# Sliding-window attention scores in the front stage: stacked query halves, doubled key rows, and a new order of tensor-engine work

A Trainium2 kernel in raw Bass, reviewed for correctness before it was run.

## The reference

~~~python
import jax, jax.numpy as jnp
from jax import lax
import numpy as np
D_MODEL = 1024
BATCH = 1
SEQ = 2048
DEPTH = 1
CHUNK = 64
N_MEM = 256
ROPE_THETA = 10000.0
EPS = 1e-6
NEG = -1e30
SWA_HEADS = 8
SWA_KV_HEADS = 2
SWA_GROUP = SWA_HEADS // SWA_KV_HEADS
SWA_HEAD_DIM = 64
SWA_WINDOW = 128
SWA_WIN_CHUNKS = SWA_WINDOW // CHUNK
MLA_HEADS = 4
MLA_Q_RANK = 192
MLA_KV_RANK = 128
MLA_NOPE_DIM = 64
MLA_ROPE_DIM = 32
MLA_QK_DIM = MLA_NOPE_DIM + MLA_ROPE_DIM
MLA_V_DIM = 64
MLA_QBLOCK = 128
MEM_HEADS = 4
MEM_HEAD_DIM = 64
COL_SWA_Q = SWA_HEADS * SWA_HEAD_DIM
COL_SWA_K = SWA_KV_HEADS * SWA_HEAD_DIM
COL_SWA_V = SWA_KV_HEADS * SWA_HEAD_DIM
COL_MLA_Q = MLA_Q_RANK
COL_MLA_KV = MLA_KV_RANK
COL_MLA_KR = MLA_ROPE_DIM
COL_MEM_Q = MEM_HEADS * MEM_HEAD_DIM
COL_SIZES = (COL_SWA_Q, COL_SWA_K, COL_SWA_V, COL_MLA_Q, COL_MLA_KV, COL_MLA_KR, COL_MEM_Q)
D_IN = sum(COL_SIZES)
SPLIT_POINTS = tuple(int(v) for v in np.cumsum(COL_SIZES)[:-1])
MIX_WIDTH = SWA_HEADS * SWA_HEAD_DIM + MLA_HEADS * MLA_V_DIM + MEM_HEADS * MEM_HEAD_DIM
D_FF = 4 * D_MODEL
kernel_name = "hybrid_swa_mla_memxattn_block"
def rms_norm(x, g):
    xf = x.astype(jnp.float32)
    y = xf * lax.rsqrt(jnp.mean(xf * xf, axis=-1, keepdims=True) + EPS)
    return (y * g.astype(jnp.float32)).astype(x.dtype)
def rope_tables(seq, dim):
    inv = 1.0 / (ROPE_THETA ** (jnp.arange(0, dim, 2, dtype=jnp.float32) / dim))
    ang = jnp.arange(seq, dtype=jnp.float32)[:, None] * inv[None, :]
    return jnp.cos(ang), jnp.sin(ang)
def apply_rope(x, cos, sin):
    d2 = x.shape[-1] // 2
    x1, x2 = x[..., :d2], x[..., d2:]
    c = cos[None, :, None, :]
    s = sin[None, :, None, :]
    return jnp.concatenate([x1 * c - x2 * s, x2 * c + x1 * s], axis=-1).astype(x.dtype)
def swa_sink_attention(q, k, v, sinks):
    B, S = q.shape[0], q.shape[1]
    nC = S // CHUNK
    W = SWA_WIN_CHUNKS
    qc = q.reshape(B, nC, CHUNK, SWA_KV_HEADS, SWA_GROUP, SWA_HEAD_DIM)
    pad = ((0, 0), ((W - 1) * CHUNK, 0), (0, 0), (0, 0))
    kp = jnp.pad(k, pad).reshape(B, nC + W - 1, CHUNK, SWA_KV_HEADS, SWA_HEAD_DIM)
    vp = jnp.pad(v, pad).reshape(B, nC + W - 1, CHUNK, SWA_KV_HEADS, SWA_HEAD_DIM)
    kb = jnp.concatenate([kp[:, j:j + nC] for j in range(W)], axis=2)
    vb = jnp.concatenate([vp[:, j:j + nC] for j in range(W)], axis=2)
    s = jnp.einsum('bnqhgd,bnkhd->bnhgqk', qc, kb).astype(jnp.float32) * (SWA_HEAD_DIM ** -0.5)
    key_chunk = jnp.arange(nC)[:, None] - (W - 1) + jnp.arange(W * CHUNK)[None, :] // CHUNK
    valid = (key_chunk >= 0)[None, :, None, None, None, :]
    s = jnp.where(valid, s, NEG)
    sink = sinks.astype(jnp.float32).reshape(SWA_KV_HEADS, SWA_GROUP)[None, None, :, :, None, None]
    m = jnp.maximum(jnp.max(s, axis=-1, keepdims=True), sink)
    p = jnp.exp(s - m)
    denom = jnp.sum(p, axis=-1, keepdims=True) + jnp.exp(sink - m)
    o = jnp.einsum('bnhgqk,bnkhd->bnqhgd', (p / denom).astype(v.dtype), vb)
    return o.reshape(B, S, SWA_HEADS * SWA_HEAD_DIM)
def mla_attention(q, k, v):
    B, S = q.shape[0], q.shape[1]
    nQB = S // MLA_QBLOCK
    scale = MLA_QK_DIM ** -0.5
    key_chunk = jnp.arange(S) // CHUNK
    q_blocks = q.reshape(B, nQB, MLA_QBLOCK, MLA_HEADS, MLA_QK_DIM).transpose(1, 0, 2, 3, 4)
    q_chunks = (jnp.arange(S) // CHUNK).reshape(nQB, MLA_QBLOCK)
    def block(args):
        qb, qch = args
        s = jnp.einsum('bqhd,bkhd->bhqk', qb, k).astype(jnp.float32) * scale
        mask = key_chunk[None, :] <= qch[:, None]
        s = jnp.where(mask[None, None], s, NEG)
        p = jax.nn.softmax(s, axis=-1)
        return jnp.einsum('bhqk,bkhd->bqhd', p.astype(v.dtype), v)
    o = lax.map(block, (q_blocks, q_chunks))
    return o.transpose(1, 0, 2, 3, 4).reshape(B, S, MLA_HEADS * MLA_V_DIM)
def memory_attention(q, k, v):
    B, S = q.shape[0], q.shape[1]
    s = jnp.einsum('bqhd,bkhd->bhqk', q, k).astype(jnp.float32) * (MEM_HEAD_DIM ** -0.5)
    p = jax.nn.softmax(s, axis=-1)
    o = jnp.einsum('bhqk,bkhd->bqhd', p.astype(v.dtype), v)
    return o.reshape(B, S, MEM_HEADS * MEM_HEAD_DIM)
def setup_inputs(seed: int = 0) -> dict:
    key = jax.random.key(seed)
    ks = jax.random.split(key, 24)
    f32 = jnp.float32
    def w(k, shape, fan_in):
        return jax.random.normal(k, shape, f32) * (fan_in ** -0.5)
    def gain(k, shape):
        return 1.0 + 0.02 * jax.random.normal(k, shape, f32)
    L = DEPTH
    return {
        "x": jax.random.normal(ks[0], (BATCH, SEQ, D_MODEL), f32),
        "mem": jax.random.normal(ks[1], (BATCH, N_MEM, D_MODEL), f32),
        "g_attn": gain(ks[2], (L, D_MODEL)),
        "w_in": w(ks[3], (L, D_MODEL, D_IN), D_MODEL),
        "swa_q_norm": gain(ks[4], (L, SWA_HEAD_DIM)),
        "swa_k_norm": gain(ks[5], (L, SWA_HEAD_DIM)),
        "swa_sinks": 0.5 * jax.random.normal(ks[6], (L, SWA_HEADS), f32),
        "mla_q_a_norm": gain(ks[7], (L, MLA_Q_RANK)),
        "mla_w_uq": w(ks[8], (L, MLA_Q_RANK, MLA_HEADS * MLA_QK_DIM), MLA_Q_RANK),
        "mla_kv_a_norm": gain(ks[9], (L, MLA_KV_RANK)),
        "mla_w_ukv": w(ks[10], (L, MLA_KV_RANK, MLA_HEADS * (MLA_NOPE_DIM + MLA_V_DIM)), MLA_KV_RANK),
        "mla_q_norm": gain(ks[11], (L, MLA_QK_DIM)),
        "mla_k_norm": gain(ks[12], (L, MLA_QK_DIM)),
        "mem_norm": gain(ks[13], (L, D_MODEL)),
        "mem_w_kv": w(ks[14], (L, D_MODEL, 2 * MEM_HEADS * MEM_HEAD_DIM), D_MODEL),
        "mem_q_norm": gain(ks[15], (L, MEM_HEAD_DIM)),
        "mem_k_norm": gain(ks[16], (L, MEM_HEAD_DIM)),
        "w_o": w(ks[17], (L, MIX_WIDTH, D_MODEL), MIX_WIDTH),
        "g_ffn": gain(ks[18], (L, D_MODEL)),
        "w_ff1": w(ks[19], (L, D_MODEL, D_FF), D_MODEL),
        "w_ff2": w(ks[20], (L, D_FF, D_MODEL), D_FF),
    }
def reference(x, mem, g_attn, w_in, swa_q_norm, swa_k_norm, swa_sinks, mla_q_a_norm, mla_w_uq,
              mla_kv_a_norm, mla_w_ukv, mla_q_norm, mla_k_norm, mem_norm, mem_w_kv, mem_q_norm,
              mem_k_norm, w_o, g_ffn, w_ff1, w_ff2):
    B, S, _ = x.shape
    cos_a, sin_a = rope_tables(S, SWA_HEAD_DIM)
    cos_r, sin_r = rope_tables(S, MLA_ROPE_DIM)
    for l in range(DEPTH):
        h = rms_norm(x, g_attn[l])
        proj = h @ w_in[l]
        sq, sk, sv, mq_a, mkv_a, mk_r, memq = jnp.split(proj, SPLIT_POINTS, axis=-1)
        qa = rms_norm(sq.reshape(B, S, SWA_HEADS, SWA_HEAD_DIM), swa_q_norm[l])
        ka = rms_norm(sk.reshape(B, S, SWA_KV_HEADS, SWA_HEAD_DIM), swa_k_norm[l])
        va = sv.reshape(B, S, SWA_KV_HEADS, SWA_HEAD_DIM)
        qa = apply_rope(qa, cos_a, sin_a)
        ka = apply_rope(ka, cos_a, sin_a)
        out_a = swa_sink_attention(qa, ka, va, swa_sinks[l])
        qb = (rms_norm(mq_a, mla_q_a_norm[l]) @ mla_w_uq[l]).reshape(B, S, MLA_HEADS, MLA_QK_DIM)
        kv = (rms_norm(mkv_a, mla_kv_a_norm[l]) @ mla_w_ukv[l]).reshape(
            B, S, MLA_HEADS, MLA_NOPE_DIM + MLA_V_DIM)
        k_nope, vb = kv[..., :MLA_NOPE_DIM], kv[..., MLA_NOPE_DIM:]
        k_rope = jnp.broadcast_to(mk_r[:, :, None, :], (B, S, MLA_HEADS, MLA_ROPE_DIM))
        kb = jnp.concatenate([k_nope, k_rope], axis=-1)
        qb = rms_norm(qb, mla_q_norm[l])
        kb = rms_norm(kb, mla_k_norm[l])
        qb = jnp.concatenate([qb[..., :MLA_NOPE_DIM],
                              apply_rope(qb[..., MLA_NOPE_DIM:], cos_r, sin_r)], axis=-1)
        kb = jnp.concatenate([kb[..., :MLA_NOPE_DIM],
                              apply_rope(kb[..., MLA_NOPE_DIM:], cos_r, sin_r)], axis=-1)
        out_b = mla_attention(qb, kb, vb)
        mkv = rms_norm(mem, mem_norm[l]) @ mem_w_kv[l]
        km, vm = jnp.split(mkv, 2, axis=-1)
        km = rms_norm(km.reshape(B, N_MEM, MEM_HEADS, MEM_HEAD_DIM), mem_k_norm[l])
        vm = vm.reshape(B, N_MEM, MEM_HEADS, MEM_HEAD_DIM)
        qm = rms_norm(memq.reshape(B, S, MEM_HEADS, MEM_HEAD_DIM), mem_q_norm[l])
        out_m = memory_attention(qm, km, vm)
        mixed = jnp.concatenate([out_a, out_b, out_m], axis=-1)
        x = x + mixed @ w_o[l]
        hf = rms_norm(x, g_ffn[l])
        x = x + jnp.square(jax.nn.relu(hf @ w_ff1[l])) @ w_ff2[l]
    return x
_drawn_inputs = setup_inputs
def setup_inputs(seed=0):
    import zlib
    import numpy as np
    out = dict(_drawn_inputs(seed))
    spreads = {}
    factors = {'g_attn': 8.0,
     'swa_q_norm': 8.0,
     'swa_k_norm': 8.0,
     'swa_sinks': 8.0,
     'mla_q_a_norm': 8.0,
     'mla_kv_a_norm': 8.0,
     'mla_q_norm': 8.0,
     'mla_k_norm': 8.0,
     'mem_norm': 8.0,
     'mem_q_norm': 8.0,
     'mem_k_norm': 8.0,
     'g_ffn': 9.482}
    for name, (base, spread) in spreads.items():
        noise = np.random.default_rng([zlib.crc32(name.encode()), seed]).standard_normal(out[name].shape)
        drawn = base * np.exp(spread * noise) if base else spread * noise
        out[name] = __import__('jax').numpy.asarray(drawn.astype(out[name].dtype))
    for name, factor in factors.items():
        out[name] = (out[name] * factor).astype(out[name].dtype)
    return out
~~~

## The kernel before

This version passed the check below.

Parts that the change does not touch are left out, as marked.

~~~python
from contextlib import ExitStack
import numpy as np
import concourse.bass as bass
from concourse import mybir
ALU = mybir.AluOpType
ACT = mybir.ActivationFunctionType
AX = mybir.AxisListType
F32 = mybir.dt.float32
F32R = mybir.dt.float32r
P = 128
SEQ, DM, FF = 2048, 1024, 4096
NMEM = 256
KD = DM // P
NT = SEQ // P
CHUNK = 64
EPS = 1e-6
THETA = 10000.0
SH, SKV, SD = 8, 2, 64
SG = SH // SKV
LH, LQR, LKR, LN, LR, LV = 4, 192, 128, 64, 32, 64
LD = LN + LR
MH, MD = 4, 64
C_K = SH * SD
C_V = C_K + SKV * SD
C_QA = C_V + SKV * SD
C_KVA = C_QA + LQR
C_KR = C_KVA + LKR
C_MQ = C_KR + LR
DIN = C_MQ + MH * MD
CUTS = [(0, C_K), (C_K, C_KVA), (C_KVA, DIN)]
HP = SH // 2
VW = 66
ROPE_W = 2 * SD
ROPE_L = 2 * LR
# ... lines 35 to 51 left out
ALONE = {}
def wait(eng, sem, value, alone=True):
    if not isinstance(value, int) or value > 0:
        eng.wait_ge(sem, value)
# ... lines 56 to 75 left out
def memory_keys_and_weights(nc, ctx, ident, A, S, W):
    with ExitStack() as c:
        def sb(name, shape, dt=F32):
            return c.enter_context(nc.sbuf_tensor("m_" + name, shape, dt))
        def ps(name, shape):
            return c.enter_context(nc.psum_tensor("m_" + name, shape, F32))
        def sem(name):
            return ctx.enter_context(nc.semaphore("m_" + name))
        NMT = NMEM // P
        KVW = 2 * MH * MD
# ... lines 86 to 126 left out
        with nc.Block() as block:
            @block.sync
            def _(sp):
# ... lines 130 to 146 left out
                sp.wait_ge(act, step(5, NMT - 1))
                sp.dma_start(S["k_mem"][0, 0:MD], k_hi[:, :, :].bitcast(F32)).then_inc(stored, 16)
                sp.wait_ge(k_lo_done, NMT)
                sp.dma_start(S["k_mem"][1, 0:MD], k_lo[:, :, :].bitcast(F32)).then_inc(stored, 16)
                sp.wait_ge(stored, 16 * 3)
            @block.gpsimd
# ... lines 153 to 164 left out
            def _(ac):
                def w_high(k):
                    ac.wait_ge(w_loaded[k // 2 % 2], 16 * (k // 4 + 1))
                    ac.activation(W["in_hi"][:, k, :], w_raw[k // 2 % 2][:, k % 2, :], ACT.Copy, scale=g_col[:, k:k + 1]).then_inc(w_hi_done, 1)
                ac.wait_ge(mem_loaded, 64)
                for b in range(NMT):
# ... lines 171 to 176 left out
                for b in range(NMT):
                    ac.wait_ge(pe_s, step(1, b))
                    ac.activation(xT_hi[b][:, :, :], pX[b][:, :, :], ACT.Copy).then_inc(act, 1)
                ac.wait_ge(g_col_loaded, 16)
                for k in range(4):
# ... lines 182 to 192 left out
                for b in range(NMT):
                    ac.wait_ge(pe_s, step(3, b))
                    ac.activation(k_hi[:, :, b * P:(b + 1) * P], pT[b][:, :, :], ACT.Copy).then_inc(act, 1)
            @block.vector
            def _(dve):
                def w_low(j):
                    for k in (2 * j, 2 * j + 1):
                        dve.wait_ge(w_hi_done, k + 1)
                        dve.scalar_tensor_tensor(out=W["in_lo"][:, k, :], in0=w_raw[j % 2][:, k % 2, :], scalar=g_col[:, k:k + 1],
                                                 in1=W["in_hi"][:, k, :].bitcast(F32), op0=ALU.mult, op1=ALU.subtract).then_inc(w_lo_done, 1)
                dve.wait_ge(mem_loaded, 64)
                dve.tensor_tensor(k_gain[:, 0, :], k_gain[:, 0, :], k_gain[:, 1, :], ALU.mult).then_inc(gain_made, 1)
# ... lines 205 to 211 left out
                for b in range(NMT):
                    dve.wait_ge(act, step(2, b))
                    dve.tensor_tensor(xT_lo[b][:, :, :], pX[b][:, :, :], xT_hi[b][:, :, :].bitcast(F32), ALU.subtract).then_inc(dve_s, 1)
                dve.wait_ge(g_col_loaded, 16)
                w_low(0)
# ... lines 217 to 241 left out
            def _(pe):
                pe.wait_ge(ident_made, 2)
                for b in range(NMT):
# ... lines 245 to 247 left out
                    ins.then_inc(pe_s, 1)
                pe.wait_ge(mw_lo_done, KD)
                for b in range(NMT):
                    pe.wait_ge(dve_s, step(2, b))
                    products(pe, pM[b][:, :], [(xT_hi[b][:, k, :], xT_lo[b][:, k, :], mw_hi[:, k, :], mw_lo[:, k, :])
                                               for k in range(KD)]).then_inc(pe_s, 1)
                for b in range(NMT):
                    pe.wait_ge(dve_s, step(5, b))
                    for h in range(MH):
                        ins = pe.transpose(pT[b][:, h, :], kn[b][:, h, :], ident[:, :])
                    ins.then_inc(pe_s, 1)
def products(pe, out, parts, st=None, first=True, last=True):
    n = len(parts) * 3
    j = 0
    for l_hi, l_lo, r_hi, r_lo in parts:
        for a, b in ((l_hi, r_hi), (l_hi, r_lo), (l_lo, r_hi)):
            ins = pe.matmul(out, a, b, start=(first and j == 0), stop=(last and j == n - 1))
            j += 1
    if st is not None:
        st.add(ins)
    return ins
def over_heads(ap, n):
    return ap.rearrange("p (a d) -> p a d", a=1).broadcast_to([ap.shape[0], n, ap.shape[1]])
def over_width(ap, d):
    return ap.rearrange("p (n a) -> p n a", a=1).broadcast_to([ap.shape[0], ap.shape[1], d])
def front(nc, ctx, ident, A, S, W):
    SCALE = float(SD) ** -0.5
    KEYS = 2 * CHUNK
    NB8 = 2 * HP
    B_PE, R_PE, C_PE, D_PE = 3, 3, 2, 2
    N_ACT, N_POOL, N_DVE = 6, 3, 12
    H_ACT, H_DVE = 4, 4
    L_ACT, L_POOL, L_DVE = 4, 3, 10
    W_DVE, V_POOL = 6, 4
    sems = []
    with ExitStack() as c:
        def sb(name, shape, dt=F32):
            return c.enter_context(nc.sbuf_tensor("p_" + name, shape, dt))
        def ps(name, shape):
            return c.enter_context(nc.psum_tensor("p_" + name, shape, F32))
        def sem(name):
            sems.append(nc.alloc_semaphore("p_" + name))
            return sems[-1]
        x = [sb(f"x{b}", [P, DM]) for b in range(2)]
        tab_s = [sb(f"tab_s{b}", [P, ROPE_W]) for b in range(2)]
        tab_l = [sb(f"tab_l{b}", [P, ROPE_L]) for b in range(2)]
        g_qk = sb("g_qk", [P, SH + SKV, SD])
# ... lines 295 to 312 left out
        turned = sb("turned", [P, SH + SKV, SD])
        mem_q = sb("mem_q", [P, MH, MD])
        lat = sb("lat", [P, 3, P])
        lat_hi = sb("lat_hi", [P, 3, P], F32R)
        lat_lo = sb("lat_lo", [P, 3, P], F32R)
        lq = sb("lq", [P, LH, LD])
        lkv = sb("lkv", [P, LH, LN + LV])
        sq_lq = sb("sq_lq", [P, LH, LD])
        sq_lk = sb("sq_lk", [P, LH, LN])
        lh = sb("lh", [P, 2, LH, LD])
        lturn = sb("lturn", [P, 2 * LH, LR])
        m_hi, m_lo = sb("m_hi", [MD, MH, P], F32R), sb("m_lo", [MD, MH, P], F32R)
        l_hi = [sb(f"l_hi{j}", [LD, LH, P], F32R) for j in range(2)]
        l_lo = [sb(f"l_lo{j}", [LD, LH, P], F32R) for j in range(2)]
        lv = sb("lv", [P, LH, 2, VW], F32R)
        q_hi = sb("q_hi", [SD, 2, SH, CHUNK], F32R)
        q_lo = sb("q_lo", [SD, 2, SH, CHUNK], F32R)
        k_hi = [sb(f"k_hi{b}", [SD, SKV, 3, CHUNK], F32R) for b in range(2)]
        k_lo = [sb(f"k_lo{b}", [SD, SKV, 3, CHUNK], F32R) for b in range(2)]
        v_own = [sb(f"v_own{b}", [P, 2, SKV * SD], F32R) for b in range(2)]
        v_mix = [sb(f"v_mix{b}", [P, 2, SKV * SD], F32R) for b in range(2)]
        sink_raw = sb("sink_raw", [P, SH])
        sink = sb("sink", [P, NB8])
        tops = sb("tops", [P, NB8])
        sums = sb("sums", [P, NB8])
        prob = sb("prob", [P, NB8, KEYS + 2])
        p_hi = sb("p_hi", [P, 2, SH * CHUNK], F32R)
        p_lo = sb("p_lo", [P, 2, SH * CHUNK], F32R)
        mo = [sb(f"mo{b}", [P, HP, P]) for b in range(2)]
        pP = [ps(f"pP{j}", [P, 512]) for j in range(2)]
        pG = ps("pG", [P, 1024])
        pB = ps("pB", [P, 512])
        pC = ps("pC", [P, 512])
# ... lines 346 to 371 left out
        def steps(eng, body, prepare=None):
# ... lines 373 to 379 left out
            for s in range(NT - 4, NT + 3):
                body(0, s)
        def first(t):
            return not t.reg and t.n == 0
        def next_of(t):
            return t.n + 1 if t.reg else min(t.n + 1, NT - 1)
        FILLS = 11
        UP = ((P, LH * LD), (LQR - P, LH * LD), (LKR, LH * (LN + LV)))
# ... lines 388 to 390 left out
        with nc.Block() as block:
            @block.sync
            def _(sp):
# ... lines 394 to 417 left out
                for h in range(SH + SKV):
                    gain = A["swa_q_norm"] if h < SH else A["swa_k_norm"]
                    sp.dma_start(g_qk[:, h, :], gain[0:1, :].broadcast_to([P, SD])).then_inc(gains_loaded, 16)
                sp.dma_start(sink_raw[:, :], A["swa_sinks"][0:1, :].broadcast_to([P, SH])).then_inc(sink_loaded, 16)
                for n in range(2):
                    load_tab_s(tile_at(0, n))
# ... lines 424 to 462 left out
            def _(pool):
                pool.memset(consts[:, 0:14], 1.0 / SD).then_inc(const_made, 1)
                wait(pool, const_made, 1)
                pool.memset(consts[:, 14:15], 1.0 / LQR).then_inc(const_made, 1)
                wait(pool, const_made, 2)
                pool.memset(consts[:, 15:16], 1.0 / LKR).then_inc(const_made, 1)
                wait(pool, const_made, 3)
                pool.memset(consts[:, 16:32], -0.5).then_inc(const_made, 1)
                wait(pool, const_made, 4)
                pool.memset(lat[:, 1, LQR - P:], 0.0).then_inc(const_made, 1)
                wait(pool, const_made, 5)
                pool.memset(k_hi[0][:, :, 2, :].bitcast(F32), 0.0).then_inc(const_made, 1)
                wait(pool, const_made, 6)
                pool.memset(k_lo[0][:, :, 2, :].bitcast(F32), 0.0).then_inc(const_made, 1)
                wait(pool, const_made, 7)
                pool.memset(v_mix[0][CHUNK:, :, :].bitcast(F32), 0.0).then_inc(const_made, 1)
                wait(pool, const_made, 8)
                pool.memset(prob[:, :, KEYS:], 0.0).then_inc(const_made, 1)
                for e in range(2):
                    wait(pool, const_made, 9 + e)
# ... lines 483 to 486 left out
                def body(i, s):
# ... lines 488 to 510 left out
                    if live(t, NT):
                        wait(pool, x_squared, t.n + 1)
                        pool.tensor_scalar(stat_x[t.b][:, 1:2], stat_x[t.b][:, 0:1], 1.0 / DM, EPS, ALU.mult, ALU.add).then_inc(x_rms, 1)
                        wait(pool, x_rms, t.n * 2 + 1)
                        wait(pool, n_act, (t.n - 1) * N_ACT)
                        pool.tensor_tensor(stat_x[t.b][:, 2:3], stat_x[t.b][:, 1:2], consts[:, 16:17], ALU.pow).then_inc(x_rms, 1)
                    t = tile_at(i, s - 2)
                    if live(t, NT):
                        wait(pool, w_dve, (t.n + 1) * W_DVE)
                        pool.tensor_tensor(prob[:, :, 0:KEYS], prob[:, :, 0:KEYS], over_width(sums[:, :], KEYS), ALU.mult).then_inc(scaled, 1)
                        wait(pool, lv_hi_done, t.n + 1)
                        wait(pool, l_act, t.n * L_ACT + 3)
# ... lines 523 to 535 left out
            def _(ac):
# ... lines 537 to 548 left out
                def keep(st, t, j):
                    a, z = CUTS[j]
                    src, by = pP[(t.b + j) % 2][:, 0:z - a], stat_x[t.b][:, 2:3]
                    wait(ac, projected, t.n * B_PE + j + 1)
                    st.add(ac.activation(proj[:, a:z], src, ACT.Copy, scale=by))
                    st.add(ac.activation(sq[:, a:z], src, ACT.Square, scale=by))
                def body(i, s):
                    t = tile_at(i, s - 2)
                    if live(t, NT):
                        st = Chain(ac, h_act, t.n, H_ACT)
                        wait(ac, r_turned, t.n * R_PE + 1)
                        wait(ac, up_made, t.n * C_PE)
                        st.add(ac.activation(lat_hi[:, :, :], pC[:, 0:3 * P].rearrange("p (a q) -> p a q", q=P), ACT.Copy))
                        wait(ac, r_turned, t.n * R_PE + 2)
                        wait(ac, scored, t.n)
                        st.add(ac.activation(q_hi[:, :, :, :].rearrange("d n h q -> d h n q"),
                                             pG[0:SD, :].rearrange("d (h n q) -> d h n q", h=SH, n=2), ACT.Copy))
                        wait(ac, r_turned, t.n * R_PE + 3)
                        src = pB[0:SD, 0:SKV * P].rearrange("d (g n q) -> d g n q", g=SKV, n=2)
                        st.add(ac.activation(k_hi[t.b][:, :, 0:2, :], src, ACT.Copy))
                        st.add(ac.activation(k_hi[1 - t.b][:, :, 2, :], src[:, :, 1, :], ACT.Copy))
                        st.end()
                    t = tile_at(i, s - 3)
                    if live(t, NT):
                        wait(ac, p_turned, t.n + 1)
                        wait(ac, weighed, t.n)
                        ac.activation(p_hi[:, :, :], pD[:, :].rearrange("p (n q) -> p n q", n=2), ACT.Copy).then_inc(p_hi_done, 1)
                    t0 = tile_at(i, s)
                    n0 = Chain(ac, n_act, t0.n, N_ACT)
                    if live(t0, NT):
                        if first(t0):
                            wait(ac, up_lo, 3)
                        wait(ac, n_dve, (t0.n - 1) * N_DVE + 7)
                        wait(ac, x_rms, (t0.n + 1) * 2)
                        keep(n0, t0, 0)
                    t = tile_at(i, s - 1)
# ... lines 585 to 593 left out
                    if live(t, NT):
                        st = Chain(ac, l_act, t.n, L_ACT)
                        wait(ac, up_made, t.n * C_PE + 1)
                        wait(ac, l_dve, (t.n - 1) * L_DVE + 6)
                        up_q = pB[:, 0:LH * LD].rearrange("p (h d) -> p h d", d=LD)
                        st.add(ac.activation(lq[:, :, :], up_q, ACT.Copy))
                        st.add(ac.activation(sq_lq[:, :, :], up_q, ACT.Square))
                        wait(ac, up_made, t.n * C_PE + 2)
                        wait(ac, lv_lo_done, t.n)
                        up_kv = pC[:, :].rearrange("p (h d) -> p h d", h=LH)
                        st.add(ac.activation(lkv[:, :, :], up_kv, ACT.Copy))
                        wait(ac, w_dve, t.n * W_DVE + 4)
                        ac.activation(prob[:, :, 0:KEYS + 1], prob[:, :, 0:KEYS + 1], ACT.Exp, scale=SCALE).then_inc(exp_done, 1)
                        wait(ac, lv_stored, 16 * t.n)
                        ac.activation(lv[:, :, 0, 0:LV], up_kv[:, :, LN:], ACT.Copy).then_inc(lv_hi_done, 1)
# ... lines 609 to 625 left out
                    if live(t0, NT):
                        wait(ac, v_split, t0.n * V_POOL)
                        wait(ac, lat_made, 2 * t0.n)
                        keep(n0, t0, 1)
                    t = tile_at(i, s + 1)
                    if live(t, NT):
                        wait(ac, x_turned, t.n + 1)
                        wait(ac, projected, (t.n - 1) * B_PE)
                        ac.activation(xT_hi[t.b][:, :, :], pG[:, :].rearrange("p (k q) -> p k q", q=P), ACT.Copy).then_inc(x_hi_done, 1)
                    t = tile_at(i, s - 1)
                    if live(t, NT):
                        wait(ac, m_turned, t.n + 1)
                        wait(ac, m_stored, 32 * t.n)
                        ac.activation(m_hi[:, :, :], pB[0:MD, :].rearrange("p (h q) -> p h q", q=P), ACT.Copy).then_inc(m_hi_done, 1)
                    t = tile_at(i, s - 3)
                    if live(t, NT):
# ... lines 642 to 645 left out
                    if live(t0, NT):
                        wait(ac, kr_kept, t0.n)
                        wait(ac, n_dve, (t0.n - 1) * N_DVE + 8)
                        keep(n0, t0, 2)
                        assert n0.k == 6
                steps(ac, body, prepare)
            @block.vector
            def _(dve):
                wait(dve, const_made, FILLS)
                def prepare():
                    wait(dve, g_up_loaded, 16 * 3)
                    for k, (r, w) in enumerate(UP):
                        wait(dve, up_hi, k + 1)
                        dve.scalar_tensor_tensor(out=up_los[k][0:r, :], in0=up_raw[k][0:r, :], scalar=g_up[0:r, k:k + 1],
                                                 in1=up_his[k][0:r, :].bitcast(F32), op0=ALU.mult, op1=ALU.subtract).then_inc(up_lo, 1)
                    wait(dve, gains_loaded, 16 * 12)
                    wait(dve, sink_made, 4)
                def body(i, s):
                    tn = tile_at(i, s - 1)
                    n = Chain(dve, n_dve, tn.n, N_DVE)
                    if live(tn, NT):
                        t = tn
                        wait(dve, n_act, (t.n + 1) * N_ACT)
                        wait(dve, lat_made, 2 * t.n)
                        n.add(dve.tensor_reduce(stat[:, 0:10], sq[:, 0:C_V].rearrange("p (h d) -> p h d", d=SD), AX.X, ALU.add))
                        n.add(dve.tensor_reduce(stat[:, 10:14], sq[:, C_MQ:].rearrange("p (h d) -> p h d", d=MD), AX.X, ALU.add))
                        n.add(dve.tensor_reduce(stat[:, 14:15], sq[:, C_QA:C_KVA], AX.X, ALU.add))
                        n.add(dve.tensor_reduce(stat[:, 15:16], sq[:, C_KVA:C_KR], AX.X, ALU.add))
                        n.link(dve.tensor_reduce(kr_sum[:, t.b:t.b + 1], sq[:, C_KR:C_MQ], AX.X, ALU.add))
                        n.link(dve.tensor_tensor(stat[:, :], stat[:, :], consts[:, 0:16], ALU.mult))
                    t = tile_at(i, s - 2)
                    if live(t, NT):
                        st = Chain(dve, h_dve, t.n, H_DVE)
                        wait(dve, h_act, t.n * H_ACT + 1)
                        st.add(dve.tensor_tensor(lat_lo[:, :, :], pC[:, 0:3 * P].rearrange("p (a q) -> p a q", q=P),
                                                 lat_hi[:, :, :].bitcast(F32), ALU.subtract))
                        wait(dve, h_act, t.n * H_ACT + 2)
                        st.add(dve.tensor_tensor(q_lo[:, :, :, :].rearrange("d n h q -> d h n q"),
                                                 pG[0:SD, :].rearrange("d (h n q) -> d h n q", h=SH, n=2),
                                                 q_hi[:, :, :, :].rearrange("d n h q -> d h n q").bitcast(F32), ALU.subtract))
                        wait(dve, h_act, t.n * H_ACT + 4)
                        src = pB[0:SD, 0:SKV * P].rearrange("d (g n q) -> d g n q", g=SKV, n=2)
                        st.add(dve.tensor_tensor(k_lo[t.b][:, :, 0:2, :], src, k_hi[t.b][:, :, 0:2, :].bitcast(F32), ALU.subtract))
                        st.add(dve.tensor_tensor(k_lo[1 - t.b][:, :, 2, :], src[:, :, 1, :], k_hi[1 - t.b][:, :, 2, :].bitcast(F32), ALU.subtract))
                        st.end()
                    t = tile_at(i, s - 3)
                    if live(t, NT):
                        wait(dve, p_hi_done, t.n + 1)
                        dve.tensor_tensor(p_lo[:, :, :], pD[:, :].rearrange("p (n q) -> p n q", n=2), p_hi[:, :, :].bitcast(F32),
                                          ALU.subtract).then_inc(p_lo_done, 1)
                    if live(tn, NT):
                        t = tn
                        wait(dve, n_pool, t.n * N_POOL + 2)
                        heads = proj[:, 0:C_V].rearrange("p (h d) -> p h d", d=SD)
                        wait(dve, r_turned, t.n * R_PE)
                        n.add(dve.tensor_tensor(nrm[:, :, :], heads, over_width(stat[:, 0:10], SD), ALU.mult))
                        wait(dve, m_turned, t.n)
                        n.add(dve.tensor_tensor(mem_q[:, :, :], proj[:, C_MQ:].rearrange("p (h d) -> p h d", d=MD),
                                                over_width(stat[:, 10:14], MD), ALU.mult))
                    tw = tile_at(i, s - 2)
                    w = Chain(dve, w_dve, tw.n, W_DVE)
                    if live(tw, NT):
                        t = tw
                        wait(dve, scored, t.n + 1)
                        src = pG[:, :].rearrange("p (b k) -> p b k", k=KEYS)
                        if first(t):
                            dve.tensor_reduce(tops[:, 0:HP], src[:, 0:HP, 0:CHUNK], AX.X, ALU.max).then_inc(first_tops, 1)
                            wait(dve, first_tops, 1)
                            w.add(dve.tensor_reduce(tops[:, HP:], src[:, HP:, :], AX.X, ALU.max))
# ... lines 715 to 747 left out
                    if live(tw, NT):
                        t = tw
                        wait(dve, exp_done, t.n + 1)
                        if first(t):
                            dve.memset(prob[:, 0:HP, CHUNK:KEYS], 0.0).then_inc(const_made, 1)
                            wait(dve, const_made, FILLS + 1)
                        wait(dve, scaled, t.n)
# ... lines 755 to 763 left out
                    if live(t, NT):
                        wait(dve, x_hi_done, t.n + 1)
                        dve.tensor_tensor(xT_lo[t.b][:, :, :], pG[:, :].rearrange("p (k q) -> p k q", q=P),
                                          xT_hi[t.b][:, :, :].bitcast(F32), ALU.subtract).then_inc(x_lo_done, 1)
                    if live(tn, NT):
                        t = tn
# ... lines 770 to 775 left out
                            wait(dve, l_hi_done, t.n * 2 + 1 + j)
                            dve.tensor_tensor(l_lo[j][:, :, :], src.rearrange("p (h q) -> p h q", q=P), l_hi[j][:, :, :].bitcast(F32),
                                              ALU.subtract).then_inc(l_lo_done, 1)
                    if live(tw, NT):
                        t = tw
                        wait(dve, l_pool, t.n * L_POOL + 2)
                        wait(dve, l_turned, t.n * D_PE)
                        wait(dve, kr_kept, t.n + 1)
                        l.add(dve.tensor_tensor(lh[:, 0, :, :], lq[:, :, :], over_width(stat_l[:, 0, :], LD), ALU.mult))
                        l.add(dve.tensor_tensor(lh[:, 1, :, 0:LN], lkv[:, :, 0:LN], over_width(stat_l[:, 1, :], LN), ALU.mult))
                        l.add(dve.tensor_tensor(lh[:, 1, :, LN:], over_heads(kr[:, t.b, :], LH),
                                                over_width(stat_l[:, 1, :], LR), ALU.mult))
                steps(dve, body, prepare)
            @block.tensor
            def _(pe):
                def cut(t, j):
                    a, z = CUTS[j]
                    prior = (t.n - 1) * N_ACT + 4 + 2 * j if j < 2 else t.n * N_ACT + 2
                    wait(pe, n_act, prior)
                    products(pe, pP[(t.b + j) % 2][:, 0:z - a],
                             [(xT_hi[t.b][:, k, :], xT_lo[t.b][:, k, :], W["in_hi"][:, k, a:z], W["in_lo"][:, k, a:z])
                              for k in range(KD)]).then_inc(projected, 1)
                def body(i, s):
                    t0 = tile_at(i, s)
                    if live(t0, NT):
                        wait(pe, x_lo_done, t0.n + 1)
                        cut(t0, 0)
                    t = tile_at(i, s - 2)
                    if live(t, NT):
                        wait(pe, h_dve, (t.n + 1) * H_DVE)
                        for n in range(2):
                            for hp in range(HP):
                                g = hp * 2 // SG
                                pick = slice(0, 3, 2) if n == 0 else slice(0, 2)
                                out = pG[:, (n * HP + hp) * KEYS:(n * HP + hp + 1) * KEYS].rearrange("p (a k) -> p a k", a=2)
                                lhs = [q[:, n, 2 * hp:2 * hp + 2, :].rearrange("d h q -> d (h q)") for q in (q_hi, q_lo)]
                                ins = products(pe, out, [(*lhs, k_hi[t.b][:, g, pick, :], k_lo[t.b][:, g, pick, :])])
                        ins.then_inc(scored, 1)
                        if first(t):
                            wait(pe, up_lo, 3)
                        r2 = LQR - P
                        products(pe, pB[:, 0:LH * LD],
                                 [(lat_hi[:, 0, :], lat_lo[:, 0, :], uq_hi[:, 0, :], uq_lo[:, 0, :]),
                                  (lat_hi[0:r2, 1, :], lat_lo[0:r2, 1, :], uq_hi[0:r2, 1, :], uq_lo[0:r2, 1, :])]).then_inc(up_made, 1)
                        products(pe, pC[:, :], [(lat_hi[:, 2, :], lat_lo[:, 2, :], ukv_hi[:, :], ukv_lo[:, :])]).then_inc(up_made, 1)
                    t = tile_at(i, s - 3)
                    if live(t, NT):
                        wait(pe, p_lo_done, t.n + 1)
                        wait(pe, v_split, (t.n + 1) * V_POOL)
                        for n in range(2):
                            v = (v_mix if n == 0 else v_own)[t.b]
                            for g in range(SKV):
                                cols, feat = slice(g * SG * CHUNK, (g + 1) * SG * CHUNK), slice(g * SD, (g + 1) * SD)
                                ins = products(pe, pD[0:SD, n * SH * CHUNK + cols.start:n * SH * CHUNK + cols.stop],
                                               [(v[:, 0, feat], v[:, 1, feat], p_hi[:, n, cols], p_lo[:, n, cols])])
                        ins.then_inc(weighed, 1)
                    if live(t0, NT):
                        cut(t0, 1)
                    t = tile_at(i, s + 1)
                    if live(t, NT):
# ... lines 836 to 887 left out
ROWS_BLK = 512
HD = DM // 2
HF = FF // 2
KH = KD // 2
UNITS = HF // P
NOPS = 7
# ... lines 894 to 897 left out
def attend_and_project(nc, ctx, ident, F, A, S):
    UQ = 512
    QT = UQ // P
    NU = SEQ // UQ
    CW = 512
    VD = 64
    LAG, GAP = 4, 4
    R32, RP, RS = 4, 5, 2
    RQ, RL = 5, 3
    KP, KR, VR = 3, 3, 4
    HC = DM // 2
    RX, RW = 4, 3
# ... lines 910 to 916 left out
    for u in range(NU):
        for hd in heads:
            n = QT * (u + 1) if hd["causal"] else NMEM // P
            U = len(units)
# ... lines 921 to 932 left out
    N, NUNITS = len(steps), len(units)
# ... lines 934 to 948 left out
    for n in reversed(range(len(chunks))):
        U = chunks[n][0]
# ... lines 951 to 953 left out
    for n in range(len(chunks)):
        U = chunks[n][0]
# ... lines 956 to 1000 left out
    NV = len(visits)
    visit_of = {x: v for v, x in enumerate(visits)}
    LOCAL = [v for v, x in enumerate(visits) if x[1] == 0]
# ... lines 1004 to 1037 left out
    with ExitStack() as c:
        def sb(name, shape, dt=F32):
            return c.enter_context(nc.sbuf_tensor(f"a_{name}", shape, dt))
        def ps(name, shape):
            return c.enter_context(nc.psum_tensor(f"a_{name}", shape, F32))
        sems = []
        def sem(name):
            sems.append(nc.alloc_semaphore(f"a_{name}"))
# ... lines 1046 to 1112 left out
        with nc.Block() as block:
            @block.sync
            def _(sp):
                with nc.allow_non_contiguous_dma(reason="one gain per feature"):
                    sp.dma_start(g_col[:, :], A["g_ffn"][0].rearrange("(k p) -> p k", p=P)).then_inc(g_loaded, 16)
                for s in slots:
                    for n in of("kp_load", s):
                        U, j, w = pieces[n]
                        hd, b = units[U]["hd"], n % KP
                        wait(sp, scored, chunk_last[n - KP] + 1 if n >= KP else 0)
                        sp.dma_start(kp_hi[1:hd["D"] + 1, b, 0:w].bitcast(F32), S[hd["k"]][0, 0:hd["D"], hd["h"], j * CW:j * CW + w]).then_inc(kp_loaded[b], 16)
                    for U in of("q_load", s):
                        hd, b = units[U]["hd"], U % RQ
                        D, c_ = hd["D"], cols(units[U]["u"])
                        wait(sp, qk_done, end_of(U - RQ) if U >= RQ else 0)
                        sp.dma_start(q_hi[1:D + 1, b, :].bitcast(F32), S[hd["q"]][0, 0:D, hd["h"], c_]).then_inc(q_loaded[b], 16)
                    for U in of("ql_load", s):
                        hd, b = units[U]["hd"], U % RL
                        D, c_ = hd["D"], cols(units[U]["u"])
                        wait(sp, qk_done, end_of(U - RL) if U >= RL else 0)
                        sp.dma_start(q_lo[1:D + 1, b, :].bitcast(F32), S[hd["q"]][1, 0:D, hd["h"], c_]).then_inc(ql_loaded[b], 16)
                    for n in of("k_load", s):
                        U, j, w = pieces[n]
# ... lines 1136 to 1167 left out
                    for t in of("h_store", s):
# ... lines 1169 to 1171 left out
                        if not e:
                            sp.dma_start(S["hop"][a, P1, :, :, rows], hT[0][:, 0:KH, :]).then_inc(h_stored[0], 16)
                            sp.dma_start(S["hop"][a, P2, :, :, rows], hT[0][:, KH:, :]).then_inc(h_stored[0], 16)
                        else:
                            sp.dma_start(S["hop"][a, P3, :, :, rows], hT[1][:, KH:, :]).then_inc(h_stored[1], 16)
                            for k, (j, src) in enumerate(((P7, tsum[:, 0, :, :]), (P5, hT[1][:, 0:KH, :]), (P6, tsum[:, 1, :, :]), (P4, tsum[:, 2, :, :]))):
                                sp.wait_ge(summed, t // 2 * 4 + k + 1)
                                sp.dma_start(S["hop"][a, j, :, :, rows], src).then_inc(t_stored, 16)
                    for j in of("t_load", s):
                        sp.wait_ge(pv_done, N)
# ... lines 1182 to 1195 left out
            def _(pool):
                pool.memset(q_hi[0:1, :, :].bitcast(F32), 0.0).then_inc(q_filled, 1)
                pool.memset(k_lo[0:1, :, :].bitcast(F32), 0.0).then_inc(q_filled, 1)
                pool.memset(q_lo[0:1, :, :].bitcast(F32), 0.0).then_inc(q_filled, 1)
                pool.memset(zeros[:, :], 0.0).then_inc(const_made, 1)
                pool.wait_ge(const_made, 1)
                pool.memset(half_[:, :], -0.5).then_inc(const_made, 1)
                pool.wait_ge(const_made, 2)
                for b in range(2):
                    pool.memset(srow[b][:, :], 1.0).then_inc(const_made, 1)
                    pool.wait_ge(const_made, 3 + b)
                pool.memset(pick[:, :, :], 0.0).then_inc(const_made, 1)
                pool.wait_ge(const_made, 5)
                for r in range(4):
                    pool.memset(pick[32 * r:32 * r + 1, r % 2, r // 2 * VD:(r // 2 + 1) * VD], 1.0).then_inc(const_made, 1)
                pool.wait_ge(const_made, 9)
                for s in slots:
# ... lines 1213 to 1238 left out
            def _(ac):
                ac.preload_act_table(ACT.Exp)
                ac.wait_ge(const_made, 9)
                for s in slots:
                    if 0 <= s < N:
# ... lines 1244 to 1249 left out
                        if d0 >= 0:
# ... lines 1251 to 1253 left out
                            ac.activation(dst[0:CHUNK, d0:], src[0:CHUNK, d0:], ACT.Exp, scale=scale)
                            ac.activation(dst[CHUNK:, d0 + CHUNK:], src[CHUNK:, d0 + CHUNK:], ACT.Exp, scale=scale).then_inc(exp_done, 1)
                        else:
                            ac.activation(dst[:, :], src[:, :], ACT.Exp, scale=scale).then_inc(exp_done, 1)
# ... lines 1258 to 1260 left out
                    for U in of("turn", s):
                        ac.wait_ge(row_turned, U + 1)
                        ac.wait_ge(q_loaded[U % RQ], 16 * (U // RQ + 1))
                        ac.activation(q_hi[0:1, U % RQ, :], pX[0:1, :, :].rearrange("a q p -> a (q p)"), ACT.Copy).then_inc(row_done, 1)
                    for U in of("stage", s):
                        wait(ac, pv_done, end_of(U))
# ... lines 1267 to 1301 left out
            def _(dve):
                dve.memset(kp_hi[0:1, :, :].bitcast(F32), 0.0).then_inc(k_filled, 1)
                dve.memset(k_hi[0:1, :, :].bitcast(F32), 1.0).then_inc(k_filled, 1)
                def chunk_max(n):
                    U, q, ch, w = chunks[n]
# ... lines 1307 to 1457 left out
def mlp(nc, ctx, F, A, S, out):
    N1 = 2 * UNITS
    KT = HF // P
    AR, WRG = 6, 6
    with ExitStack() as c:
# ... lines 1463 to 1465 left out
        def ps(name, shape):
            return c.enter_context(nc.psum_tensor(f"f_{name}", shape, F32))
        def sem(name):
            return ctx.enter_context(nc.semaphore(f"f_{name}"))
        KB = 1024
        TOP = [0, 16 * KB, 32 * KB, 48 * KB, 80 * KB, 96 * KB, 112 * KB]
        SLOT, SUMS, KEEP, TMP = 128 * KB, 156 * KB, 168 * KB, 196 * KB
# ... lines 1473 to 1535 left out
        STEPS = NOPS * KT
        Q1, Q2, Q6, Q7, Q4, Q5, Q3 = range(NOPS)
        RIGHT_SUMS_AT = [AR + 1 + n * 13 // 8 for n in range(KT)]
        STREAM = {Q1: (0, 0), Q2: (1, 0), Q6: (0, 0), Q3: (1, 1)}
# ... lines 1540 to 1558 left out
        ENDS = {Q2: (0, 0), Q4: (1, 0), Q5: (1, 1), Q3: (0, 1)}
# ... lines 1560 to 1926 left out
def hybrid_block(nc, x, mem, g_attn, w_in, swa_q_norm, swa_k_norm, swa_sinks, mla_q_a_norm, mla_w_uq,
                 mla_kv_a_norm, mla_w_ukv, mla_q_norm, mla_k_norm, mem_norm, mem_w_kv, mem_q_norm,
                 mem_k_norm, w_o, g_ffn, w_ff1, w_ff2, rope, out):
    A = dict(x=x, mem=mem, g_attn=g_attn, w_in=w_in, swa_q_norm=swa_q_norm, swa_k_norm=swa_k_norm,
# ... lines 1931 to 1934 left out
    def dram(name, shape, dt=F32):
        return nc.dram_tensor(f"s_{name}", shape, dt, kind="Internal").ap()
    S = dict(
# ... lines 1938 to 1944 left out
    with ExitStack() as ctx:
        alone = ctx.enter_context(nc.semaphore("alone"))
        for e in (nc.gpsimd, nc.sync, nc.tensor):
            ALONE[e.engine] = alone
        ident = ctx.enter_context(nc.sbuf_tensor("ident", [P, P], F32))
        with ExitStack() as c:
            W = dict(in_hi=c.enter_context(nc.sbuf_tensor("w_in_hi", [P, KD, DIN], F32R)),
                                in_lo=c.enter_context(nc.sbuf_tensor("w_in_lo", [P, KD, DIN], F32R)))
            memory_keys_and_weights(nc, ctx, ident, A, S, W)
            front(nc, ctx, ident, A, S, W)
        with ExitStack() as c:
            base = nc.sbuf_base
            F = dict(base=base,
                     w1_raw=[nc.alloc_sbuf_tensor_at(f"w1_raw{b}", [P, 2, KD, P], F32, offset=base + 65536 + 8192 * b) for b in range(2)],
                     w1_loaded=[ctx.enter_context(nc.semaphore(f"w1_loaded{b}")) for b in range(2)],
                     w1_view=A["w_ff1"][0].rearrange("(k p) f -> p k f", p=P))
            TOP = [base + 16384 * j for j in range(4)]
# ... lines 1962 to 1964 left out
            F["t_loaded"] = [ctx.enter_context(nc.semaphore(f"f_t_loaded{j}")) for j in range(NOPS)]
            F["t_hi_done"], F["t_lo_done"] = (ctx.enter_context(nc.semaphore(f"f_t_{x}_done")) for x in ("hi", "lo"))
            attend_and_project(nc, ctx, ident, F, A, S)
            room = c.enter_context(nc.sbuf_tensor("room", [P, 204 * 256], F32))
            mlp(nc, ctx, F, A, S, out)
INPUTS = ["x", "mem", "g_attn", "w_in", "swa_q_norm", "swa_k_norm", "swa_sinks", "mla_q_a_norm", "mla_w_uq",
          "mla_kv_a_norm", "mla_w_ukv", "mla_q_norm", "mla_k_norm", "mem_norm", "mem_w_kv", "mem_q_norm",
          "mem_k_norm", "w_o", "g_ffn", "w_ff1", "w_ff2"]
def kernel(**inputs):
# ... lines 1974 to 1977 left out
    for name, a in [(n, inputs[n]) for n in INPUTS] + [("rope", rope_table())]:
        a = np.ascontiguousarray(a)
        arrays[f"in_{name}"] = a
        args.append(nc.dram_tensor(f"in_{name}", a.shape, mybir.dt.from_np(a.dtype), kind="ExternalInput").ap())
    out = nc.dram_tensor("out", (1, SEQ, DM), F32, kind="ExternalOutput").ap()
# ... lines 1983 to 1986 left out
~~~

## The change

The change shortens the score computation of the sliding-window heads. `q_hi` and `q_lo` become the two partition halves of one tile `q_st`, and `k_hi` is written to both halves. One 128-row matmul then yields `q_hi·k_hi + q_lo·k_hi`, a 64-row matmul adds `q_hi·k_lo`, and each block takes two passes where it took three. The last two K-steps of `cut(t0, 0)` and the latent up-projections are placed between score blocks, so that the tensor engine has other banks to write meanwhile.

~~~diff
--- before.py
+++ after.py
@@ -275,9 +275,9 @@
     KEYS = 2 * CHUNK
     NB8 = 2 * HP
     B_PE, R_PE, C_PE, D_PE = 3, 3, 2, 2
     N_ACT, N_POOL, N_DVE = 6, 3, 12
-    H_ACT, H_DVE = 4, 4
+    H_ACT, H_DVE = 6, 4
     L_ACT, L_POOL, L_DVE = 4, 3, 10
     W_DVE, V_POOL = 6, 4
     sems = []
     with ExitStack() as c:
@@ -324,11 +324,11 @@
         m_hi, m_lo = sb("m_hi", [MD, MH, P], F32R), sb("m_lo", [MD, MH, P], F32R)
         l_hi = [sb(f"l_hi{j}", [LD, LH, P], F32R) for j in range(2)]
         l_lo = [sb(f"l_lo{j}", [LD, LH, P], F32R) for j in range(2)]
         lv = sb("lv", [P, LH, 2, VW], F32R)
-        q_hi = sb("q_hi", [SD, 2, SH, CHUNK], F32R)
-        q_lo = sb("q_lo", [SD, 2, SH, CHUNK], F32R)
-        k_hi = [sb(f"k_hi{b}", [SD, SKV, 3, CHUNK], F32R) for b in range(2)]
+        q_st = sb("q_st", [P, 2, SH, CHUNK], F32R)
+        q_hi, q_lo = q_st[0:SD, :, :, :], q_st[SD:, :, :, :]
+        k_hi = [sb(f"k_hi{b}", [P, SKV, 3, CHUNK], F32R) for b in range(2)]
         k_lo = [sb(f"k_lo{b}", [SD, SKV, 3, CHUNK], F32R) for b in range(2)]
         v_own = [sb(f"v_own{b}", [P, 2, SKV * SD], F32R) for b in range(2)]
         v_mix = [sb(f"v_mix{b}", [P, 2, SKV * SD], F32R) for b in range(2)]
         sink_raw = sb("sink_raw", [P, SH])
@@ -564,10 +564,11 @@
                         st.add(ac.activation(q_hi[:, :, :, :].rearrange("d n h q -> d h n q"),
                                              pG[0:SD, :].rearrange("d (h n q) -> d h n q", h=SH, n=2), ACT.Copy))
                         wait(ac, r_turned, t.n * R_PE + 3)
                         src = pB[0:SD, 0:SKV * P].rearrange("d (g n q) -> d g n q", g=SKV, n=2)
-                        st.add(ac.activation(k_hi[t.b][:, :, 0:2, :], src, ACT.Copy))
-                        st.add(ac.activation(k_hi[1 - t.b][:, :, 2, :], src[:, :, 1, :], ACT.Copy))
+                        for rows in (slice(0, SD), slice(SD, P)):
+                            st.add(ac.activation(k_hi[t.b][rows, :, 0:2, :], src, ACT.Copy))
+                            st.add(ac.activation(k_hi[1 - t.b][rows, :, 2, :], src[:, :, 1, :], ACT.Copy))
                         st.end()
                     t = tile_at(i, s - 3)
                     if live(t, NT):
                         wait(ac, p_turned, t.n + 1)
@@ -684,10 +685,10 @@
                                                  pG[0:SD, :].rearrange("d (h n q) -> d h n q", h=SH, n=2),
                                                  q_hi[:, :, :, :].rearrange("d n h q -> d h n q").bitcast(F32), ALU.subtract))
                         wait(dve, h_act, t.n * H_ACT + 4)
                         src = pB[0:SD, 0:SKV * P].rearrange("d (g n q) -> d g n q", g=SKV, n=2)
-                        st.add(dve.tensor_tensor(k_lo[t.b][:, :, 0:2, :], src, k_hi[t.b][:, :, 0:2, :].bitcast(F32), ALU.subtract))
-                        st.add(dve.tensor_tensor(k_lo[1 - t.b][:, :, 2, :], src[:, :, 1, :], k_hi[1 - t.b][:, :, 2, :].bitcast(F32), ALU.subtract))
+                        st.add(dve.tensor_tensor(k_lo[t.b][:, :, 0:2, :], src, k_hi[t.b][0:SD, :, 0:2, :].bitcast(F32), ALU.subtract))
+                        st.add(dve.tensor_tensor(k_lo[1 - t.b][:, :, 2, :], src[:, :, 1, :], k_hi[1 - t.b][0:SD, :, 2, :].bitcast(F32), ALU.subtract))
                         st.end()
                     t = tile_at(i, s - 3)
                     if live(t, NT):
                         wait(dve, p_hi_done, t.n + 1)
@@ -787,38 +788,54 @@
                                                 over_width(stat_l[:, 1, :], LR), ALU.mult))
                 steps(dve, body, prepare)
             @block.tensor
             def _(pe):
-                def cut(t, j):
+                def cut(t, j, ks=range(KD)):
                     a, z = CUTS[j]
                     prior = (t.n - 1) * N_ACT + 4 + 2 * j if j < 2 else t.n * N_ACT + 2
-                    wait(pe, n_act, prior)
-                    products(pe, pP[(t.b + j) % 2][:, 0:z - a],
-                             [(xT_hi[t.b][:, k, :], xT_lo[t.b][:, k, :], W["in_hi"][:, k, a:z], W["in_lo"][:, k, a:z])
-                              for k in range(KD)]).then_inc(projected, 1)
+                    if ks[0] == 0:
+                        wait(pe, n_act, prior)
+                    ins = products(pe, pP[(t.b + j) % 2][:, 0:z - a],
+                                   [(xT_hi[t.b][:, k, :], xT_lo[t.b][:, k, :], W["in_hi"][:, k, a:z], W["in_lo"][:, k, a:z])
+                                    for k in ks], first=ks[0] == 0, last=ks[-1] == KD - 1)
+                    if ks[-1] == KD - 1:
+                        ins.then_inc(projected, 1)
+                def up(t, k):
+                    if first(t) and k == 0:
+                        wait(pe, up_lo, 3)
+                    if k == 2:
+                        products(pe, pC[:, :], [(lat_hi[:, 2, :], lat_lo[:, 2, :], ukv_hi[:, :], ukv_lo[:, :])]).then_inc(up_made, 1)
+                        return
+                    r = (P, LQR - P)[k]
+                    ins = products(pe, pB[:, 0:LH * LD], [(lat_hi[0:r, k, :], lat_lo[0:r, k, :], uq_hi[0:r, k, :], uq_lo[0:r, k, :])],
+                                   first=k == 0, last=k == 1)
+                    if k == 1:
+                        ins.then_inc(up_made, 1)
                 def body(i, s):
                     t0 = tile_at(i, s)
                     if live(t0, NT):
                         wait(pe, x_lo_done, t0.n + 1)
-                        cut(t0, 0)
+                        cut(t0, 0, range(0, 6))
                     t = tile_at(i, s - 2)
                     if live(t, NT):
                         wait(pe, h_dve, (t.n + 1) * H_DVE)
-                        for n in range(2):
-                            for hp in range(HP):
-                                g = hp * 2 // SG
-                                pick = slice(0, 3, 2) if n == 0 else slice(0, 2)
-                                out = pG[:, (n * HP + hp) * KEYS:(n * HP + hp + 1) * KEYS].rearrange("p (a k) -> p a k", a=2)
-                                lhs = [q[:, n, 2 * hp:2 * hp + 2, :].rearrange("d h q -> d (h q)") for q in (q_hi, q_lo)]
-                                ins = products(pe, out, [(*lhs, k_hi[t.b][:, g, pick, :], k_lo[t.b][:, g, pick, :])])
-                        ins.then_inc(scored, 1)
-                        if first(t):
-                            wait(pe, up_lo, 3)
-                        r2 = LQR - P
-                        products(pe, pB[:, 0:LH * LD],
-                                 [(lat_hi[:, 0, :], lat_lo[:, 0, :], uq_hi[:, 0, :], uq_lo[:, 0, :]),
-                                  (lat_hi[0:r2, 1, :], lat_lo[0:r2, 1, :], uq_hi[0:r2, 1, :], uq_lo[0:r2, 1, :])]).then_inc(up_made, 1)
-                        products(pe, pC[:, :], [(lat_hi[:, 2, :], lat_lo[:, 2, :], ukv_hi[:, :], ukv_lo[:, :])]).then_inc(up_made, 1)
+                        wait(pe, h_act, (t.n + 1) * H_ACT)
+                        for b in range(NB8):
+                            n, hp = b // HP, b % HP
+                            g = hp * 2 // SG
+                            pick = slice(0, 3, 2) if n == 0 else slice(0, 2)
+                            out = pG[:, b * KEYS:(b + 1) * KEYS].rearrange("p (a k) -> p a k", a=2)
+                            q = q_st[:, n, 2 * hp:2 * hp + 2, :].rearrange("d h q -> d (h q)")
+                            pe.matmul(out, q, k_hi[t.b][:, g, pick, :], start=True, stop=False)
+                            ins = pe.matmul(out, q[0:SD, :], k_lo[t.b][:, g, pick, :], start=False, stop=True)
+                            if b == NB8 - 1:
+                                ins.then_inc(scored, 1)
+                            if b in (0, 2) and live(t0, NT):
+                                cut(t0, 0, range(6 + b // 2, 7 + b // 2))
+                            if b in (3, 5, 6):
+                                up(t, (3, 5, 6).index(b))
+                    elif live(t0, NT):
+                        cut(t0, 0, range(6, KD))
                     t = tile_at(i, s - 3)
                     if live(t, NT):
                         wait(pe, p_lo_done, t.n + 1)
                         wait(pe, v_split, (t.n + 1) * V_POOL)
~~~

## The check

The check is the build for the chip, then a run in the instruction-level simulator with its race detector on. The run must end, and the outputs must be finite and agree with the reference within bounds. The ways it can end:

A. it passes
B. a data race: two accesses to the same memory (SBUF, PSUM or DRAM) that nothing orders, a PSUM bank conflict among them
C. a semaphore race: a wait that different increments can meet, or an increment or clear that is not ordered with a wait and can change what the wait sees
D. deadlock or hang: instructions wait on each other for ever, whether the build finds the cycle, the simulator stops, or the run times out
E. NaN or inf turns up in an output or on the way
F. wrong values: finite, but they differ from the reference by more than the check allows
G. a read of memory that was never written or still holds another tile's data, or an access out of bounds
H. the build refuses the kernel: no space, an operand or instruction that the hardware rules do not allow, or a check of the builder such as low-precision accumulation
I. the chip stops the program with an error

## The review, before the run

**PSUM bank pB, least trusted.** PE writes the transposed keys there, and both ACT and DVE read `pB[0:SD, 0:SKV * P]`.
- ACT's chain is now `lat_hi` (1), `q_hi` (2), lower `k_hi` (3, 4), upper `k_hi` (5, 6). Steps 3 to 6 all read `src`, which is pB.
- DVE still starts `k_lo` at `wait(dve, h_act, t.n * H_ACT + 4)`. In the old code 4 was the last ACT read of pB, so ACT had left the bank. Now two ACT reads remain.
- For tile 0, DVE is released at `h_act` = 4 and reads 256 columns and then 128 columns of pB. At the same time ACT reads the same 256 and 128 columns for steps 5 and 6.
- Both use partitions 0 to 63 of one bank, and no semaphore orders them in either direction. This recurs for all 16 tiles.
- The bytes are only read, and the values copied are right. However, the Trainium skill's page "PSUM — Partial Sum Buffer" counts a ScalarE read against a VectorE read on one bank and quadrant as a collision. It measured an error on every execute.
- The earlier visible pairs avoid this overlap. `lat_lo` reads pC while ACT moves to pG, and `q_lo` reads pG while ACT moves to pB.
- Waiting for `(t.n + 1) * H_ACT` before `k_lo` would close it. The open question is whether the detector counts two reads.

**q_st.** ACT writes rows 0:64 after `wait(ac, scored, t.n)`. DVE writes rows 64:128 after `h_act` + 2. PE waits for all of `h_dve` and `h_act`. Safe.

**k_hi.** Upper rows are covered by the new `wait(pe, h_act, (t.n + 1) * H_ACT)`. Rewrites follow `scored, t.n`, so tile t-1's scores are done. The pool's memset of `k_hi[0][:, :, 2, :]` now spans 128 rows, so the first tile's upper half is initialised. DVE reads only `[0:SD]`, which steps 3 and 4 have filled.

**Counts.** H_ACT is 1 + 1 + 2·2 = 6, and H_DVE remains 4. `up_made` gets two per tile, pB first and pC second. `projected` gets one per cut, only where `ks[-1] == KD - 1`. The pieces are 0..5, 6 and 7; the `elif` supplies 6..7 at steps where no tile is being scored. In the drain, `live(t0, NT)` stops the extra pieces.

**Accumulation groups.** pG holds four 128-column blocks per bank. Each block finishes its two matmuls before the next block's `start=True`. The open groups of pP and pB lie in other banks. `up` passes `first=k == 0, last=k == 1`, so pB is one group.

**PE against readers of pB and pC.** `up` follows the complete `h_act` and `h_dve` waits, so neither bank is overwritten early.

**Deadlock.** The end of `cut(t0, 0)` now follows `h_dve` of tile s-2. ACT's h-chain comes before `keep(n0, t0, 0)`. DVE's h-chain needs ACT's h-chain and, from the waits ahead of it, `n_act` of tile s-1. Neither needs `projected` of t0, so no cycle forms. The `up_lo` wait is met long before step 2.

**Layout and build.** The output starts at partition 64 from inputs at 0. DVE's SBUF input starts at 0 and its other tensor input is in PSUM, so two SBUF inputs do not start in different quadrants. Matmul operands agree at 128 and 64 rows. SBUF falls by 4 KiB per partition.

**Numerics.** The same three products are summed, with `lo·lo` still dropped.

Chances: A 38, B 54, C 2, D 2, E 0.5, F 1, G 1, H 1, I 0.5.

Forecast: B.

## The result

The version failed with a data race.

~~~text
PsumBankConflict: PSUM bank conflict (core 0): DVE READ(p_pB) and the earlier Activation READ(p_pB) both use PSUM bank 4, partitions 0-31, and nothing orders them: the earlier instruction is Activation instruction #61 and engine DVE is only synchronized with Activation instructions through #59. Two engines may not access one 2048-byte PSUM bank within the same 32-partition quadrant at the same time, reads included and whether or not their bytes overlap (here partitions 0-63 on Activation and 0-63 on DVE): the bank is one single-ported RAM per partition and the hardware does not arbitrate. On trn2 the NEFF runs to completion and NRT reports TRAINIUM_NC_ERROR_TYPE_PSUM_COLLISION (NRT_EXEC_COMPLETED_WITH_ERR, code 1004), a colliding read can return corrupted data and a colliding Activation or DVE write is mostly dropped; measured for every pairing of a PE write, an Activation read or write and a DVE read or write in one block, clean across quadrants and across banks. Order the two with a semaphore wait, or put them on different banks. (neuron-cc's scheduler fences such pairs, in a pass concourse does not run; Tile serializes the accesses to each PSUM bank.)
Prior Instruction I-1428 : ACT Activation out=[dt.float32r@p_k_hi1_set+24704:[[384, 64], [192, 2], [1, 64]]] in=[dt.float32@p_pB_set+64:[[512, 64], [128, 2], [1, 64]], 0, 1, 0] func=ActivationFunctionType.Copy  update:S[p_h_act]++1
Current Instruction I-2329 : DVE TensorTensor wait:S[p_h_act]>=4 out=[dt.float32r@p_k_lo0_set:[[384, 64], [192, 2], [1, 128]]] in=[dt.float32@p_pB_set:[[512, 64], [1, 256]], dt.float32@p_k_hi0_set:[[384, 64], [192, 2], [1, 128]]] op=AluOpType.subtract  update:S[p_h_dve]++1
~~~

## The repair

A later version passed the same check. Against the failing version:

~~~diff
--- before.py
+++ after.py
@@ -559,21 +559,22 @@
                         wait(ac, r_turned, t.n * R_PE + 1)
                         wait(ac, up_made, t.n * C_PE)
                         st.add(ac.activation(lat_hi[:, :, :], pC[:, 0:3 * P].rearrange("p (a q) -> p a q", q=P), ACT.Copy))
                         wait(ac, r_turned, t.n * R_PE + 2)
                         wait(ac, scored, t.n)
                         st.add(ac.activation(q_hi[:, :, :, :].rearrange("d n h q -> d h n q"),
                                              pG[0:SD, :].rearrange("d (h n q) -> d h n q", h=SH, n=2), ACT.Copy))
                         wait(ac, r_turned, t.n * R_PE + 3)
                         src = pB[0:SD, 0:SKV * P].rearrange("d (g n q) -> d g n q", g=SKV, n=2)
-                        for rows in (slice(0, SD), slice(SD, P)):
-                            st.add(ac.activation(k_hi[t.b][rows, :, 0:2, :], src, ACT.Copy))
-                            st.add(ac.activation(k_hi[1 - t.b][rows, :, 2, :], src[:, :, 1, :], ACT.Copy))
+                        st.add(ac.activation(k_hi[t.b][0:SD, :, 0:2, :], src, ACT.Copy))
+                        st.link(ac.activation(k_hi[1 - t.b][0:SD, :, 2, :], src[:, :, 1, :], ACT.Copy))
+                        st.add(ac.activation(k_hi[t.b][SD:, :, 0:2, :], k_hi[t.b][0:SD, :, 0:2, :].bitcast(F32), ACT.Copy))
+                        st.add(ac.activation(k_hi[1 - t.b][SD:, :, 2, :], k_hi[1 - t.b][0:SD, :, 2, :].bitcast(F32), ACT.Copy))
                         st.end()
                     t = tile_at(i, s - 3)
                     if live(t, NT):
                         wait(ac, p_turned, t.n + 1)
                         wait(ac, weighed, t.n)
                         ac.activation(p_hi[:, :, :], pD[:, :].rearrange("p (n q) -> p n q", n=2), ACT.Copy).then_inc(p_hi_done, 1)
                     t0 = tile_at(i, s)
                     n0 = Chain(ac, n_act, t0.n, N_ACT)
                     if live(t0, NT):
~~~

## Why

**The fault.** The change doubled the ACT copies of the turned keys. `for rows in (slice(0, SD), slice(SD, P)):` issues four activations, and all four read `src`, which is `pB[0:SD, 0:SKV * P]`. In the h-chain they are steps 3 to 6, after `lat_hi` and `q_hi`. `H_ACT` was raised from 4 to 6 to match, and PE gained a wait for the full count.

DVE's wait before `k_lo` stayed at `wait(dve, h_act, t.n * H_ACT + 4)`. Before the change, 4 was the h-chain's last ACT read of pB, so this wait meant two things: `k_hi` is written, and ACT has left the bank. Afterwards it means only that the lower rows are written. Steps 5 and 6 still read pB, and nothing orders them with the two `k_lo` subtractions, which read pB as well.

**The message, counted out.**
- DVE's instruction carries `wait:S[p_h_act]>=4`. Since `t.n * 6 + 4` is 4 only for `t.n` = 0, this is tile 0. Its output `p_k_lo0_set` and its 256 pB columns make it the first `k_lo` line.
- ACT's instruction writes `p_k_hi1_set+24704`. One row of `k_hi` is 2·3·64 = 384 elements, and 64·384 + 128 = 24704. That is partition 64, slot 2: the upper-half copy to `k_hi[1 - t.b]`, step 6.
- Step 6 is Activation instruction #61. DVE is synchronized through #59, two earlier, which is step 4. Step 5 is just as unordered, though the message does not name it.
- ACT reads pB from column 64, DVE from column 0, both on partitions 0-63. The rule goes by bank and quadrant and counts reads, so it is a `PsumBankConflict` although no byte is changed.

The same expressions run for every live tile, so by the code the pair recurs each time. The message reports the pair of tile 0.

**The repair.** What removes the fault is the new source of the upper copies: they read `k_hi[t.b][0:SD, :, 0:2, :]` and `k_hi[1 - t.b][0:SD, :, 2, :]` in SBUF. The h-chain's last ACT read of pB is step 4 again, and the unchanged DVE wait orders it before `k_lo`. This is a cure, because the second reader has left the bank. ACT and DVE may now both read the lower rows of `k_hi`, but that is SBUF and neither writes those rows there.

The change of `st.add` to `st.link` on step 4 does not act on the ACT–DVE race. It belongs to the new dependence: steps 5 and 6 read what steps 3 and 4 wrote on the same engine. The body of `Chain` is not printed. The use `n.link(...)` directly before a `tensor_tensor` that reads and rewrites `stat` fits a step that is waited for. Writing `[0:SD]` and `[SD:]` in place of the `rows` loop is only spelling.

**Not settled.** The run does not show how far the two reads would overlap in time. Raising the DVE wait to `(t.n + 1) * H_ACT` would also order the pair by the code, at the price of a later `k_lo`; not run. It is also not shown whether the repaired copies would pass without `link`.

## On a chip

Yes, wherever the two reads overlap in time, and the wait lets DVE start as soon as step 4 completes, while ACT goes on to steps 5 and 6 on the same bank. Whether DVE has finished `q_lo` and is waiting by then is not shown. The Trainium skill's page "PSUM — Partial Sum Buffer" reports ScalarE-read against VectorE-read on one bank and quadrant as measured on trn2: the run completes with status 1004, and colliding readers mostly get wrong data, which here would go into `k_hi` and `k_lo`. This kernel itself was not run on a chip in anything shown.

## The review in hindsight

The review was right, in letter and in place. The deciding step was to number the chain again after the change ("lower `k_hi` (3, 4), upper `k_hi` (5, 6). Steps 3 to 6 all read `src`, which is pB") and hold that against the unchanged `+ 4`: "In the old code 4 was the last ACT read of pB, so ACT had left the bank. Now two ACT reads remain." The message confirms it, with step 6 as #61 against a DVE synchronized only through #59.

One flaw is in the weighting. It left 38 for A and wrote "The open question is whether the detector counts two reads", although the page it cited names reads against reads as a collision. The code offered a hint too: in the old h-chain, each DVE wait sat after that chain's last ACT read of the bank, as the review itself noted for pC and pG.

Its proposed fix, a later DVE wait, differs from the repair, which moves the upper copies to an SBUF source and leaves the wait alone. Both would remove the unordered pair by the code; only the second was run.

## What to carry to other kernels

When a change adds instructions to a counted chain, look up every wait on that semaphore with a fixed offset and ask what else the old number guaranteed. A wait placed for "the data is written" may also have meant "the other engine has left this PSUM bank". Treat two reads of one PSUM bank and quadrant by different engines as a conflict that needs ordering. If a second copy of the same data is wanted, taking it from the SBUF result frees the bank, but the copy then depends on an earlier write and needs its own wait.
